# A change to a kernel

A Trainium2 kernel in raw Bass. Each change is traced through the code before it is run; then its result is given, and at the end why.

## The inputs

From the reference program:

~~~python
D_MODEL = 1024
BATCH = 1
SEQ = 512
DEPTH = 1
DEC_BATCH = 1
DEC_SEQ = 512
PAST_LEN = 128
GRID_W = 64
HA = 4
DK_A = 128
DV_A = 128
CONV_K = 5
CHUNK = 64
HB = 8
DH_B = 64
WIN_ROWS = 8
WIN_COLS = 16
N_EXPERTS = 16
EC_FACTOR = 2
D_EXPERT = 2048
RMS_EPS = 1e-6
N_MOD = 6
A_QKV_W = HA * DK_A * 2 + HA * DV_A
A_Z_W = HA * DV_A
A_W = HA * DV_A
B_W = HB * DH_B
IN_WIDTHS = (A_QKV_W, A_Z_W, 2 * HA, 2 * HA, B_W, B_W, B_W, D_MODEL, D_MODEL)
IN_WIDTH = sum(IN_WIDTHS)
kernel_name = "hybrid_deltanet_natten_ec_moe_encoder"
_drawn_inputs = setup_inputs
def setup_inputs(seed: int = 0) -> dict:
    key = jax.random.key(seed)
    ks = jax.random.split(key, 24)
    nrm = lambda k, shp, s: jax.random.normal(k, shp, jnp.float32) * s
    dt = jnp.exp(jax.random.uniform(ks[10], (DEPTH, 2, HA), jnp.float32,
                                    minval=float(np.log(1e-3)), maxval=float(np.log(1e-1))))
    return {
        "x_prompt": nrm(ks[0], (BATCH, SEQ, D_MODEL), 1.0),
        "x_sample": nrm(ks[1], (DEC_BATCH, DEC_SEQ, D_MODEL), 1.0),
        "c_prompt": nrm(ks[2], (BATCH, D_MODEL), 1.0),
        "c_sample": nrm(ks[3], (DEC_BATCH, D_MODEL), 1.0),
        "w_ada": nrm(ks[4], (DEPTH, D_MODEL, N_MOD * D_MODEL), D_MODEL ** -0.5),
        "b_ada": nrm(ks[5], (DEPTH, N_MOD * D_MODEL), 0.02),
        "norm1_g": 1.0 + nrm(ks[6], (DEPTH, D_MODEL), 0.02),
        "w_in": nrm(ks[7], (DEPTH, D_MODEL, IN_WIDTH), D_MODEL ** -0.5),
        "conv_w": nrm(ks[8], (DEPTH, CONV_K, A_QKV_W), CONV_K ** -0.5),
        "a_log": jnp.log(jax.random.uniform(ks[9], (DEPTH, 2, HA), jnp.float32, minval=1.0, maxval=16.0)),
        "dt_bias": dt + jnp.log(-jnp.expm1(-dt)),
        "gn_w": 1.0 + nrm(ks[11], (DEPTH, DV_A), 0.02),
        "rpb": nrm(ks[12], (DEPTH, HB, 2 * WIN_ROWS - 1, 2 * WIN_COLS - 1), 0.02),
        "w_oa": nrm(ks[13], (DEPTH, A_W, D_MODEL), A_W ** -0.5),
        "w_ob": nrm(ks[14], (DEPTH, B_W, D_MODEL), B_W ** -0.5),
        "w_out": nrm(ks[15], (DEPTH, D_MODEL, D_MODEL), D_MODEL ** -0.5),
        "norm2_g": 1.0 + nrm(ks[16], (DEPTH, D_MODEL), 0.02),
        "w_router": nrm(ks[17], (DEPTH, D_MODEL, N_EXPERTS), D_MODEL ** -0.5),
        "w_gate": nrm(ks[18], (DEPTH, N_EXPERTS, D_MODEL, D_EXPERT), D_MODEL ** -0.5),
        "w_up": nrm(ks[19], (DEPTH, N_EXPERTS, D_MODEL, D_EXPERT), D_MODEL ** -0.5),
        "w_down": nrm(ks[20], (DEPTH, N_EXPERTS, D_EXPERT, D_MODEL), D_EXPERT ** -0.5),
        "final_g": 1.0 + nrm(ks[21], (D_MODEL,), 0.02),
    }
def setup_inputs(seed=0):
    import zlib
    import numpy as np
    out = dict(_drawn_inputs(seed))
    spreads = {}
    factors = {'norm1_g': 3.298, 'gn_w': 4.468, 'rpb': 7.283, 'norm2_g': 2.814, 'final_g': 2.756}
    for name, (base, spread) in spreads.items():
        noise = np.random.default_rng([zlib.crc32(name.encode()), seed]).standard_normal(out[name].shape)
        drawn = base * np.exp(spread * noise) if base else spread * noise
        out[name] = __import__('jax').numpy.asarray(drawn.astype(out[name].dtype))
    for name, factor in factors.items():
        out[name] = (out[name] * factor).astype(out[name].dtype)
    return out
~~~

## The kernel

This version passes the check below. Parts that the changes do not touch are left out, as marked.

~~~python
from contextlib import ExitStack
import concourse.bass as bass
from concourse import mybir
F32 = mybir.dt.float32
F32R = mybir.dt.float32r
U32 = mybir.dt.uint32
ALU = mybir.AluOpType
ACT = mybir.ActivationFunctionType
AX_X = mybir.AxisListType.X
P = 128
D_MODEL = 1024
SEQ = 512
GROUPS = 2
TOK = GROUPS * SEQ
KD = D_MODEL // P
TPG = SEQ // P
NT = TOK // P
GRID_W = 64
ROWS = SEQ // GRID_W
# ... lines 20 to 22 left out
CHUNK = 64
NCHUNK = SEQ // CHUNK
HB = 8
# ... lines 26 to 40 left out
ADA_BLOCK = 512
ADA_FIRST = 2 * D_MODEL // ADA_BLOCK
ADA_TILES = ADA_BLOCK // P
EARLY_TILES = (3 * HB * DH + 2 * D_MODEL) // P
GATE_TILE = 3 * HB * DH // P
BETA, CUM, ECUM, BECUM, EREST, LOGD, ETOT = range(7)
NQ = 8
VB, VN1, VC = 0, 16, 24
VROWS = 40
CROWS = 12 * CONV_K + 1
LEVELS = 6
WCOLS = 48
RPB_C = 2 * WIN_COLS - 1
RPB_R = 2 * WIN_ROWS - 1
# ... lines 55 to 62 stand in the diff
    def did(self, ins):
        ins.then_inc(self.sem, 1)
        self.n += 1
    def settle(self):
        self.eng.wait_ge(self.sem, self.before + self.n)
    def do(self, ins):
        self.did(ins)
        self.settle()
def bcast(ap, axis, n):
    ap = ap.unsqueeze(axis)
    shape = list(ap.shape)
    shape[axis] = n
    return ap.to_broadcast(shape)
def prime(eng, *sems):
    for sem in sems:
        eng.sem_inc(sem, 1)
def shared_buffers(nc, ctx):
    def sb(name, shape, dt=F32):
        return ctx.enter_context(nc.sbuf_tensor(name, shape, dt))
# ... lines 82 to 87 left out
    m["sc"] = sb("sc", [P, KD, GROUPS])
# ... lines 89 to 91 left out
def first_buffers(nc, ctx, m):
    def sb(name, shape):
        return ctx.enter_context(nc.sbuf_tensor(name, shape, F32))
    def sem(name):
        return ctx.enter_context(nc.semaphore(name))
    first = {"levelmask": sb("levelmask", [P, 2, LEVELS, CHUNK]), "posmask": sb("posmask", [P, 2, CHUNK]),
             "uptoc": sb("uptoc", [P, 2, CHUNK]), "identc": sb("identc", [P, CHUNK]),
             "cqkv": sb("cqkv", [P, 2, 3, SEQ])}
    spare = m["hT"][:, :, :].rearrange("p k t -> p (k t)")
    ends = [0, HB * RPB_RUN, HB * RPB_RUN + BIAS_W, HB * RPB_RUN + BIAS_W + TOK, HB * RPB_RUN + BIAS_W + TOK + SEQ]
    rel, outside, cz, on = [spare[:, ends[i]:ends[i + 1]] for i in range(4)]
# ... lines 103 to 106 left out
    both = first["cqkv"][:, :, :, :].rearrange("p i b c -> p (i b c)")
    first["qT"] = [both[:, 0:TOK].rearrange("p (g t) -> p g t", g=GROUPS)]
    first["kT"] = [both[:, TOK:2 * TOK].rearrange("p (g t) -> p g t", g=GROUPS)]
    first["vT"] = both[:, 2 * TOK:3 * TOK].rearrange("p (g t) -> p g t", g=GROUPS)
# ... lines 111 to 115 left out
    first["v_in"] = sem("v_in")
# ... lines 117 to 127 left out
def load_tile(eng, a, wraw, w_in, tile):
    w = a["w_in"].rearrange("a (k p) n -> p (a k) n", p=P)
    c = proj_column(tile)
    eng.dma_start(wraw[tile % 4], w[:, :, c:c + P]).then_inc(w_in[tile % 4], 16)
def load_unit(eng, conv_dram, first, n):
    h, g = divmod(n, GROUPS)
    src = conv_dram.rearrange("(w p) t -> p w t", p=P)[:, 4 * h:4 * h + 4, g * SEQ:(g + 1) * SEQ]
    eng.dma_start(first["cqkv"][:, n % 2, :, :], src[:, 0:3, :]).then_inc(first["cqkv_in"][n % 2], 16)
def load_z(eng, conv_dram, first, n):
    h, g = divmod(n, GROUPS)
    src = conv_dram.rearrange("(w p) t -> p w t", p=P)[:, 4 * h + 3, g * SEQ:(g + 1) * SEQ]
    eng.dma_start(first["cz"][:, n % 2, :], src).then_inc(first["cz_in"][n % 2], 16)
def phase_front(nc, a, m, ps, conv_dram, early_dram, mod_dram, first):
# ... lines 141 to 148 left out
    with ExitStack() as ctx:
        def sb(name, shape, dt=F32):
            return ctx.enter_context(nc.sbuf_tensor(name, shape, dt))
        sems = []
        def sem(name):
            sems.append(nc.alloc_semaphore(name))
            return sems[-1]
# ... lines 156 to 160 left out
        rows = sb("rows", [VROWS, P])
# ... lines 162 to 189 left out
        same = sb("same", [P, P])
# ... lines 191 to 257 left out
        with nc.Block() as block:
            @block.sync
            def _(sp):
# ... lines 261 to 270 left out
                for dst, src in (
                    (rows[VB:VB + 16, :], a["b_ada"][:, 0:2 * D_MODEL].rearrange("a (r c) -> (a r) c", c=P)),
                    (rows[VN1:VN1 + 8, :], a["norm1_g"].rearrange("a (r c) -> (a r) c", c=P)),
                    (rows[VC:VC + 16, :], a["c"].rearrange("a (r c) -> (a r) c", c=P)),
                    (crows[0:60, :], a["conv_w"].rearrange("a t (r c) -> (a t r) c", c=P)),
                    (crows[60:61, :], a["gn_w"]),
                ):
                    sp.dma_start(dst, src).then_inc(vec_in, 16)
# ... lines 279 to 304 left out
                for tile in range(PROJ_TILES):
# ... lines 306 to 318 left out
                    if 8 <= tile < 8 + REL_LOADS:
# ... lines 320 to 323 left out
                        src = bass.AP(a["rpb"].tensor, RPB_FRONT - 15 * c - 8, [[HB * RPB_LEN, ROWS], [RPB_LEN, HB], [1, RPB_RUN]])
                        sp.dma_start(first["rel"][8 * c:8 * c + 8, :, :], src).then_inc(first["rel_in"], 16)
# ... lines 326 to 345 left out
            def _(pool):
                st = Steps(pool, pool_step)
                st.did(pool.memset(m["ident"][:, :], 0.0))
# ... lines 349 to 356 left out
                pool.affine_select(out=m["ident"][:, :], in_=m["ident"][:, :], compare_op=ALU.not_equal, fill=1.0,
# ... lines 358 to 362 left out
                st.did(pool.memset(m["upto"][0:CHUNK, 0, CHUNK:P], 0.0))
                st.did(pool.memset(m["upto"][CHUNK:P, 1, 0:CHUNK], 0.0))
                for c in range(2):
                    own = slice(c * CHUNK, (c + 1) * CHUNK)
# ... lines 367 to 372 left out
                pool.tensor_copy(sc32[:, :, 0:GROUPS], m["sc"][:, :, :]).then_inc(sc32_done, 1)
# ... lines 374 to 404 left out
                    if normed(tile):
                        for g in range(GROUPS):
                            j = norm_index(tile, g)
                            u = GROUPS * tile + g
                            pool.wait_ge(silu_done, n_conv[u] + 1)
                            if j >= 2:
                                pool.wait_ge(norm_ps, j - 1)
                            pool.tensor_tensor(sq[j % 2][:, :], out[u % 4][:, :], out[u % 4][:, :], ALU.mult).then_inc(sq_done, 1)
                pool.wait_ge(msq_done, 2)
                pool.tensor_tensor(m["rqk"][:, :, :, :].rearrange("p h b t -> p (h b t)"), msq[:, :, :, :].rearrange("p h b t -> p (h b t)"),
                                   m["neghalf"][:, 0:1].to_broadcast([P, 2 * HA * NT]),
                                   ALU.pow).then_inc(rqk_done, 1)
                outside = first["outside"]
                pool.wait_ge(smallT_ps, GROUPS)
# ... lines 419 to 427 stand in the diff
                                       pattern=[[slope, x1 - x0], [0, 8]], channel_multiplier=cm).then_inc(outside_done, 1)
            @block.tensor
            def _(pe):
                def ada_piece(q):
                    part, k = divmod(q, KD)
                    bank = (7, 5, 6)[part]
                    pe.wait_ge(ada_in[ADA_SLOT[q]], 16 * ADA_COUNT[q])
                    for b in range(4):
                        mm = pe.matmul(ps[32 * b:32 * b + 32, bank, :], sc32[:, k, :], ada[ADA_SLOT[q]][:, b * ADA_BLOCK:(b + 1) * ADA_BLOCK],
                                       start=(k == 0), stop=(k == KD - 1))
                    mm.then_inc(ada_ps, 1)
                def turn_x(n):
                    g, k = divmod(n, KD)
# ... lines 441 to 444 left out
                    for t in range(TPG):
                        mm = pe.transpose(ps[:, 1 + n % XT_BANKS, t * P:(t + 1) * P], xt[:, g * TPG + t, k * P:(k + 1) * P],
                                          m["ident"][:, :])
# ... lines 448 to 500 left out
                pe.transpose(ps[:, 0, 0:VROWS], rows[:, :], m["ident"][0:VROWS, 0:VROWS])
                pe.transpose(ps[:, 0, P:P + CROWS], crows[:, :], m["ident"][0:CROWS, 0:CROWS]).then_inc(vec_ps, 1)
# ... lines 503 to 514 left out
                for j in range(4):
                    mm = pe.transpose(ps[:, 0, j * P:(j + 1) * P], modrow[:, j * P:(j + 1) * P], m["ident"][:, :])
# ... lines 517 to 531 left out
            def _(act):
                st = Steps(act, act_step)
                act.wait_ge(vec_ps, 1)
                act.activation(m["sc"][:, :, :], ps[:, 0, VC:VC + 16].rearrange("p (g k) -> p k g", g=GROUPS),
                               ACT.Silu).then_inc(vec_sb, 1)
                act.activation(m["vecT"][:, :], ps[:, 0, 0:VROWS], ACT.Copy).then_inc(vec_sb, 1)
                act.activation(m["convT"][:, :], ps[:, 0, P:P + CROWS], ACT.Copy).then_inc(vec_sb, 1)
# ... lines 539 to 544 left out
                def keep_x(g):
                    for n in range(KD * g + 1, KD * (g + 1), 2):
                        act.wait_ge(xT_ps, n + 1)
                        act.activation(hT[:, n % KD, g * SEQ:(g + 1) * SEQ], ps[:, 1 + n % XT_BANKS, :], ACT.Copy).then_inc(xT_act, 1)
# ... lines 549 to 552 left out
                def split(tile):
# ... lines 554 to 556 left out
                    act.activation(whi[tile % 3][:, :, :], wraw[tile % 4], ACT.Copy).then_inc(whi_done, 1)
                def take(u):
                    tile, g = divmod(u, GROUPS)
                    act.wait_ge(proj_ps, u + 1)
                    if convolved(tile):
# ... lines 562 to 564 left out
                        act.activation(pre[:, c % 2, 2:SEQ + 2], ps[:, u % 4, :], ACT.Copy).then_inc(taken, 1)
                    else:
# ... lines 567 to 572 left out
                        else:
                            act.activation(out[u % 4][:, :].rearrange("p (c r) -> p r c", r=ROWS),
                                           ps[:, u % 4, :].rearrange("p (r c) -> p r c", r=ROWS), ACT.Copy,
# ... lines 576 to 580 left out
                def keep_small(g):
                    act.wait_ge(smallT_ps, g + 1)
                    act.wait_ge(ssq_done, NT)
                    act.activation(smallT[:, g, :], ps[:, 7, :], ACT.Copy).then_inc(smallT_sb, 1)
# ... lines 585 to 610 left out
                act.activation(modrow[:, :], ps[:, 7, :], ACT.Copy).then_inc(modrow_sb, 1)
# ... lines 612 to 635 left out
            def _(dve):
# ... lines 637 to 716 left out
                def compact():
                    dve.wait_ge(mask_full, 1)
                    for c in range(2):
                        own = slice(c * CHUNK, (c + 1) * CHUNK)
                        dve.tensor_copy(first["levelmask"][own, :, :, :], fullmask[own, :, :, own]).then_inc(mask_taken, 1)
                        sd.did(dve.tensor_copy(first["uptoc"][own, :, :], m["upto"][own, :, own]))
                        sd.did(dve.tensor_copy(first["identc"][own, :], m["ident"][own, own]))
                dve.wait_ge(consts, 2)
                for d in range(2):
                    for c in range(2):
                        own = slice(c * CHUNK, (c + 1) * CHUNK)
                        sd.did(dve.tensor_scalar(first["posmask"][own, d, :], m["upto"][own, 1 - d, own], -BIG, BIG,
                                                 ALU.mult, ALU.add))
                dve.tensor_reduce(sel[:, :], m["ident"][:, :].rearrange("p (b i) -> p i b", b=4)[:, 0:4 * HA, :], AX_X,
# ... lines 731 to 766 left out
                        dve.wait_ge(norm_ps, NORMS)
                        ss = ps[:, 4, 0:2 * HA * NT].rearrange("p (h b t) -> p h b t", h=HA, b=2)
                        dve.tensor_scalar(msq[:, :, 0, :], ss[:, :, 0, :], EPS, float(DK), ALU.add, ALU.mult).then_inc(msq_done, 1)
                        dve.tensor_scalar(msq[:, :, 1, :], ss[:, :, 1, :], EPS, None, ALU.add).then_inc(msq_done, 1)
                        dve.wait_ge(brow_in, 16 * 8)
                        for part in range(2):
                            dve.wait_ge(ada_ps, KD * (part + 2))
                            dve.tensor_tensor(brow[:, part, :], ps[:, 5 + part, :], brow[:, part, :], ALU.add).then_inc(mod_done, 1)
                dve.wait_ge(rqk_done, 1)
        nc.clear_and_free_semaphores(sems)
        nc.all_engine_barrier()
def load_pair(eng, early_dram, first, h):
    v = early_dram[0:GATE_TILE * P, :].rearrange("(b h p) (g t) -> b h p g t", p=P, b=3, g=GROUPS)
    eng.dma_start(first["qT"][h % 2], v[0, h]).then_inc(first["qk_in"][h % 2], 16)
# ... lines 781 to 787 stand in the diff
def phase_deltanet(nc, a, m, ps, conv_dram, early_dram, first):
    NU = HA * GROUPS
    LV = LEVELS - 1
    NC1 = NCHUNK - 1
    tab, rqk = m["tab"], m["rqk"]
    levelmask, posmask, uptoc, identc = first["levelmask"], first["posmask"], first["uptoc"], first["identc"]
    cqkv, cz = first["cqkv"], first["cz"]
    HALVES = [slice(0, CHUNK), slice(CHUNK, P)]
    HW = TPG * CHUNK
    with ExitStack() as ctx:
        def sb(name, shape, dt=F32):
            return ctx.enter_context(nc.sbuf_tensor(name, shape, dt))
        sems = []
        def sem(name):
            sems.append(nc.alloc_semaphore(name))
            return sems[-1]
        vnew = [sb(f"vnew{d}", [P, TPG, P]) for d in range(2)]
        wT = [sb(f"wT{d}", [P, TPG, 2, CHUNK]) for d in range(2)]
# ... lines 806 to 815 left out
        gsum = [sb(f"gsum{d}", [P, TPG, CHUNK]) for d in range(2)]
        dec = [sb(f"dec{d}", [P, TPG, CHUNK]) for d in range(2)]
        xb = [sb(f"xb{d}", [P, TPG, CHUNK]) for d in range(2)]
        xq = [[sb(f"xq{i}{d}", [P, 2, TPG, CHUNK]) for d in range(2)] for i in range(2)]
        inv = [sb(f"inv{d}", [P, 2, TPG, CHUNK]) for d in range(2)]
        state = [spare[:, 4 * SEQ + d * TOK:4 * SEQ + (d + 1) * TOK].rearrange("p (i c) -> p i c", i=NCHUNK) for d in range(2)]
# ... lines 822 to 825 left out
        on = first["on"]
# ... lines 827 to 871 left out
        def chunks(d):
            return range(NCHUNK) if d == 0 else range(NCHUNK - 1, -1, -1)
# ... lines 874 to 881 left out
        with nc.Block() as block:
# ... lines 883 to 896 left out
            def _(pool):
                def times(dst, src, quantity, n, d):
                    return pool.tensor_tensor(dst[:, :, :], src[:, :, :], bcast(tab[:, quantity, tiles(n), head(n, d)], 2, P), ALU.mult)
# ... lines 900 to 905 left out
                def make_gsum(n):
                    if n >= 1:
                        pool.wait_ge(row_ps, 2 * n)
                    for d in range(2):
                        pool.tensor_tensor(gsum[d][:, :, :], bcast(uptoc[:, d, :], 1, TPG),
                                           bcast(tab[:, LOGD, tiles(n), head(n, d)], 2, CHUNK), ALU.mult).then_inc(gsum_done, 1)
# ... lines 912 to 923 left out
                def make_inv0(n, d, side):
                    i = n % 2
                    if side == 0:
# ... lines 927 to 929 left out
                        src = xb[d][:, :, :]
                    else:
                        pool.wait_ge(xq_sb[d], n + 1)
                        src = xq[i][d][:, 0, :, :]
                    pool.tensor_tensor(inv[d][:, side, :, :], src, bcast(levelmask[:, (d + side) % 2, 0, :], 1, TPG),
# ... lines 935 to 963 left out
            def _(pe):
                ident = m["ident"][:, :]
                def turn(dst, src, done):
                    for t in range(TPG):
                        mm = pe.transpose(ps[:, dst, t * P:(t + 1) * P], src[:, t, :], ident)
                    mm.then_inc(done, 1)
                def token_major(dst, n, b, done):
                    for t in range(TPG):
                        mm = pe.transpose(ps[:, dst, t * P:(t + 1) * P], cqkv[:, n % 2, b, t * P:(t + 1) * P], ident)
# ... lines 973 to 987 left out
                def rows(n):
# ... lines 989 to 993 left out
                    for d in range(2):
                        for half in HALVES:
                            mm = pe.matmul(ps[half, 2 + d, 0:HW], m["ones"][half, 0:CHUNK], gsum[d][half, :, :], start=True, stop=True)
# ... lines 997 to 1005 left out
                def gram(n, i):
# ... lines 1007 to 1009 left out
                    for t in range(TPG):
                        for half in HALVES:
                            mm = pe.matmul(ps[half, 4 + 2 * i, t * CHUNK:(t + 1) * CHUNK], (knT, qnT)[i][:, t, half], knT[:, t, half],
# ... lines 1013 to 1018 left out
                def small_turns(dst, lo, src):
                    for t in range(TPG):
                        for half in HALVES:
                            mm = pe.matmul(ps[half, dst, lo + t * CHUNK:lo + (t + 1) * CHUNK], src[half, t, :], identc[half, :],
# ... lines 1023 to 1034 left out
                def y(n, lv, d):
# ... lines 1036 to 1040 left out
                    for t in range(TPG):
                        for half in HALVES:
                            mm = pe.matmul(ps[half, d, t * CHUNK:(t + 1) * CHUNK], xq[n % 2][d][half, 0, t, :], inv[d][half, 0, t, :],
# ... lines 1044 to 1047 left out
                def upd(n, lv, d):
# ... lines 1049 to 1055 left out
                    for t in range(TPG):
                        for half in HALVES:
                            cols = slice(t * CHUNK, (t + 1) * CHUNK)
# ... lines 1059 to 1063 left out
                def uw(n):
# ... lines 1065 to 1072 left out
                    for d in range(2):
                        pe.wait_ge(kbe_done, 2 * n + d + 1)
                        for t in range(TPG):
                            for i, half in enumerate(HALVES):
                                mm = pe.matmul(ps[:, 4 + 2 * d + i, t * CHUNK:(t + 1) * CHUNK], kbe[d][half, t, :], inv[d][half, 1, t, :],
                                               start=True, stop=True)
                        mm.then_inc(w_ps[d], 1)
                def scan_ws(n, i):
                    for d in range(2):
                        t, half = place(chunks(d)[i])
                        pe.wait_ge(state_done[d], n * NC1 + i)
                        pe.matmul(ps[half, 5 + 2 * d, 0:P], wT[d][:, t, half.start // CHUNK, :], state[d][:, i, :],
# ... lines 1085 to 1113 left out
                rows(0)
# ... lines 1115 to 1123 left out
                for n in range(NU):
                    more = n + 1 < NU
                    for lv in range(LV):
# ... lines 1127 to 1136 left out
                        if lv == LV - 1 and more:
                            rows(n + 1)
# ... lines 1139 to 1143 left out
                    for i in range(1, NCHUNK):
# ... lines 1145 to 1171 left out
            def _(act):
# ... lines 1173 to 1176 left out
                def channels(n):
                    for i, dst in enumerate((knT, qnT)):
# ... lines 1179 to 1181 left out
                        act.activation(dst[:, :, :], ps[:, i, :], ACT.Copy).then_inc(chn_sb, 1)
                def qe_turned(n):
                    for d in range(2):
# ... lines 1185 to 1187 left out
                        act.activation(qeT[n % 2][d][:, :, :], ps[:, d, :], ACT.Copy).then_inc(qeT_sb, 1)
                def xq_turned(n, d):
# ... lines 1190 to 1192 left out
                    act.activation(xq[n % 2][d][:, :, :, :].rearrange("p s t c -> p (s t c)"), ps[:, (2, 4)[d], :], ACT.Copy).then_inc(xq_sb[d], 1)
# ... lines 1194 to 1206 left out
                for n in range(NU):
# ... lines 1208 to 1210 left out
                    for lv in range(1, LV):
                        for d in range(2):
                            act.wait_ge(invT_ps[d], n * (LV - 1) + lv)
                            act.activation(inv[d][:, 1, :, :], bank(5 + 2 * d), ACT.Copy).then_inc(invT_sb[d], 1)
                    for d in range(2):
# ... lines 1216 to 1221 left out
                        act.activation(vnew[d][:, :, :], ps[:, d, :], ACT.Copy).then_inc(u_sb[d], 1)
                    for d in range(2):
                        act.wait_ge(w_ps[d], n + 1)
                        for i in range(2):
                            act.activation(wT[d][:, :, i, :], bank(4 + 2 * d + i), ACT.Copy).then_inc(w_sb[d], 1)
# ... lines 1227 to 1234 left out
            def _(dve):
                def normalize(dst, b, src, n, done):
                    h = n // GROUPS
                    dve.tensor_tensor(dst[:, :, :], ps[:, src, :].rearrange("p (t c) -> p t c", t=TPG),
# ... lines 1239 to 1258 left out
                def differences(n):
                    for d in range(2):
# ... lines 1261 to 1263 left out
                        for t in range(TPG):
                            tt = n % GROUPS * TPG + t
                            dve.scalar_tensor_tensor(out=dec[d][:, t, :], in0=ps[:, 2 + d, t * CHUNK:(t + 1) * CHUNK],
                                                     scalar=tab[:, CUM, tt, head(n, d):head(n, d) + 1], in1=posmask[:, d, :],
                                                     op0=ALU.subtract, op1=ALU.add).then_inc(diff_done, 1)
                def make_x(n, d):
# ... lines 1270 to 1273 left out
                    for t in range(TPG):
                        tt = n % GROUPS * TPG + t
                        ins = dve.scalar_tensor_tensor(out=xb[d][:, t, :], in0=ps[:, 4, t * CHUNK:(t + 1) * CHUNK],
# ... lines 1277 to 1309 left out
                for n in range(NU):
# ... lines 1311 to 1338 left out
                    for i in range(NCHUNK):
# ... lines 1340 to 1363 left out
                                make_qk(n + 1, 0)
                            if i == 6:
                                make_x(n + 1, 1)
                    if more:
                        make_qk(n + 1, 1)
                mean_square(NU - 1)
                normed_out(NU - 1)
                gated_out(NU - 1)
        nc.clear_and_free_semaphores(sems)
        nc.all_engine_barrier()
def phase_attention(nc, a, m, ps, early_dram, first, late):
    NW = PAIRS * GROUPS * 2 * TPG
    PER_PAIR = NW // PAIRS
    GTILES = 2 * KD
# ... lines 1378 to 1386 stand in the diff
        def sb(name, shape, dt=F32):
            return ctx.enter_context(nc.sbuf_tensor(name, shape, dt))
        def sem(name):
            return ctx.enter_context(nc.semaphore(name))
        bias = sb("bias", [P, 2, BIAS_W])
        qk1 = sb("qk1", [P, 2, GROUPS, SEQ])
# ... lines 1393 to 1405 stand in the diff
        ghi = [sb(f"ghi{i}", [P, KD, P], F32R) for i in range(2)]
        glo = [sb(f"glo{i}", [P, KD, P], F32R) for i in range(2)]
        gates_out = sb("gates_out", [P, GROUPS, SEQ])
        gst = [gates_out[:, g, :] for g in range(GROUPS)]
        wg_in = first["wg_in"]
        ghi_done = sem("ghi_done")
        glo_done = sem("glo_done")
        gate_ps = sem("gate_ps")
        gate_sb = sem("gate_sb")
        gate_out = [sem(f"gate_out{g}") for g in range(GROUPS)]
# ... lines 1416 to 1421 stand in the diff
        low_done = sem("low_done")
        exp_done = sem("exp_done")
        pT_ps = sem("pT_ps")
        pT_sb = sem("pT_sb")
        pv_ps = sem("pv_ps")
        rden_done = sem("rden_done")
        scaled = sem("scaled")
        ob_done = sem("ob_done")
        def unit(w):
            h, r = divmod(w, PER_PAIR)
            g, r = divmod(r, 2 * TPG)
# ... lines 1433 to 1439 stand in the diff
        V_AT = {0: (0, 0), 1: (0, 1)}
        for h in range(PAIRS):
            OUT_AT[PER_HEADS * h + 6] = (h, 0)
            OUT_AT[PER_HEADS * h + 10] = (h, 1)
            if h + 1 < PAIRS:
                V_AT[PER_HEADS * h + 7] = (h + 1, 0)
                V_AT[PER_HEADS * h + 11] = (h + 1, 1)
        SLOTS = NPAIR + 3
        with nc.Block() as block:
            @block.sync
            def _(sp):
                load_gate(sp, a, first, 1)
                load_pair(sp, early_dram, first, 1)
                for tile in range(2, GTILES):
                    sp.wait_ge(glo_done, tile - 1)
                    load_gate(sp, a, first, tile)
                    h = tile // 4 + 1
                    if tile % 4 == 2 and h < PAIRS:
                        sp.wait_ge(vt_ps, GROUPS * h)
                        load_v(sp, early_dram, first, h)
                    if tile % 4 == 1 and 2 <= h < PAIRS:
                        sp.wait_ge(s_ps, PER_PAIR * (h - 1))
                        load_pair(sp, early_dram, first, h)
                sp.wait_ge(gate_out[0], 16 * (KD + 1))
                load_merge_gate(sp, early_dram, late, 0)
                sp.wait_ge(glo_done, GTILES - 1)
# ... lines 1466 to 1471 stand in the diff
                            pool.wait_ge(sc_done, PER_PAIR * h - (1 - hp))
                        for kind, (x0, x1) in enumerate(KINDS):
                            nx = x1 - x0
                            src = rel[:, 2 * h + hp, x0 * RPB_R:x1 * RPB_R]
                            at = slice(KIND_AT[kind], KIND_AT[kind] + nx * 8)
                            pool.tensor_tensor(bias[:, hp, at].rearrange("p (x r) -> p x r", r=8),
                                               src.rearrange("p (x r) -> p x r", r=RPB_R)[:, :, 0:8],
                                               outside[:, at].rearrange("p (x r) -> p x r", r=8),
                                               ALU.subtract).then_inc(bias_done, 1)
            @block.tensor
            def _(pe):
                ident = m["ident"][:, :]
                products = iter(range(GUNITS * TERMS))
                def gates(count):
                    for _ in range(count):
                        u, r = divmod(next(products), TERMS)
                        k, term = divmod(r, 3)
                        tile, g = divmod(u, GROUPS)
                        if r == 0:
                            pe.wait_ge(glo_done, tile + 1)
                            if u >= 2:
                                pe.wait_ge(gate_sb, u - 1)
                        w = (ghi, ghi, glo)[term][tile % 2][:, k, :]
                        x = (hh, hl, hh)[term][:, k, g * SEQ:(g + 1) * SEQ]
                        mm = pe.matmul(ps[:, u % 2, :], w, x, start=(r == 0), stop=(r == TERMS - 1))
                        if r == TERMS - 1:
# ... lines 1498 to 1504 stand in the diff
                        mm = pe.transpose(ps[:, 6 + g, t * P:(t + 1) * P], vT[:, g, t * P:(t + 1) * P], ident)
# ... lines 1506 to 1537 stand in the diff
                        scores(2 * s)
                        scores(2 * s + 1)
                    if 2 <= s < NPAIR + 2:
                        values(s - 2)
                    if s in V_AT:
                        turn_v(*V_AT[s])
                    if 1 <= s < NPAIR + 1:
                        turn(2 * s - 2)
                        turn(2 * s - 1)
                    if s < NPAIR:
                        gates(TERMS)
                assert not list(products)
            @block.scalar
            def _(act):
                gates_v = early_dram[GATE_TILE * P:, :].rearrange("(j p) t -> j p t", p=P)
                def split(tile):
                    act.wait_ge(wg_in[tile % 2], 16 * (tile // 2 + 1))
                    if tile >= 2:
                        act.wait_ge(gate_ps, GROUPS * (tile - 1))
                    act.activation(ghi[tile % 2][:, :, :], wg[tile % 2][:, :, :], ACT.Copy).then_inc(ghi_done, 1)
                def keep_gate(u):
                    tile, g = divmod(u, GROUPS)
                    act.wait_ge(gate_ps, u + 1)
                    if tile >= 1:
                        act.wait_ge(gate_out[g], 16 * tile)
                    act.activation(gst[g], ps[:, u % 2, :], ACT.Copy).then_inc(gate_sb, 1)
                    act.wait_ge(gate_sb, u + 1)
                    act.dma_start(gates_v[tile][:, g * SEQ:(g + 1) * SEQ], gst[g]).then_inc(gate_out[g], 16)
                def keep_probs(v):
                    h, g, hp, t = unit(v)
# ... lines 1568 to 1574 stand in the diff
                    if w >= 2:
                        act.wait_ge(pT_ps, w - 1)
                    if w >= 4:
                        act.wait_ge(rden_done, w - 3)
                    act.activation(pr[:, w % 2, 0:width(t)], sc[:, w % 2, 0:width(t)], ACT.Exp, scale=-1.0,
                                   bias=low[:, w % 2:w % 2 + 1],
                                   accum_out=den[:, w % 4:w % 4 + 1]).then_inc(exp_done, 1)
                split(0)
                for s in range(SLOTS):
                    if 1 <= s < NPAIR + 1:
                        keep_gate(s - 1)
                    if s in V_AT:
                        h, g = V_AT[s]
# ... lines 1588 to 1594 stand in the diff
                    if s < NPAIR:
                        expose(2 * s)
                        expose(2 * s + 1)
                        if s % 2 == 0 and s // 2 + 1 < GTILES:
                            split(s // 2 + 1)
                for g in range(GROUPS):
                    act.wait_ge(gate_out[g], 16 * GTILES)
            @block.vector
            def _(dve):
                def split(tile):
                    dve.wait_ge(ghi_done, tile + 1)
                    dve.tensor_tensor(glo[tile % 2][:, :, :], wg[tile % 2][:, :, :], ghi[tile % 2][:, :, :].bitcast(F32),
                                      ALU.subtract).then_inc(glo_done, 1)
                def biased(w):
                    h, g, hp, t = unit(w)
                    n = width(t)
                    if g == 0 and t == 0:
                        dve.wait_ge(bias_done, 6 * h + 3 * (hp + 1))
                    dve.wait_ge(s_ps, w + 1)
                    if w >= 2:
                        dve.wait_ge(exp_done, w - 1)
                    at = KIND_AT[KIND_OF[t]]
                    dve.tensor_tensor(sc[:, w % 2, 0:n], ps[:, 2 + w % 2, 0:n], bias[:, hp, at:at + n],
                                      ALU.subtract).then_inc(sc_done, 1)
                    dve.wait_ge(sc_done, w + 1)
                    dve.tensor_reduce(low[:, w % 2:w % 2 + 1], sc[:, w % 2, 0:n], AX_X, ALU.min).then_inc(low_done, 1)
                def scale(v):
                    h, g, hp, t = unit(v)
                    n = width(t)
# ... lines 1624 to 1628 left out
                    dve.tensor_scalar(pr[:, v % 2, 0:n], pr[:, v % 2, 0:n], rden[:, v % 4:v % 4 + 1], None, ALU.mult).then_inc(scaled, 1)
# ... lines 1630 to 1645 left out
FW = D_EXPERT // QUARTERS
FT = FW // P
HALF = KD * FW // 2
TURNS = [("u", 0), ("g", 1), ("u", 1), ("d", 0), ("g", 2), ("u", 2), ("d", 1), ("g", 3), ("u", 3), ("d", 2), ("g", 0), ("d", 3)]
TURNS_LAST = TURNS[:10] + TURNS[11:]
RAW_SLOTS = 8
def load_half(eng, a, raw, raw_in, e, kind, n, half, slot, ahead=0):
    w = a[{"g": "w_gate", "u": "w_up", "d": "w_down"}[kind]].rearrange("a e (k p) n -> p (a e) k n", p=P)[:, ahead:]
    if kind == "d":
        k, k0 = FT // 2, n * FT + half * (FT // 2)
        src = w[:, bass.ds(e, 1), k0:k0 + k, :]
    else:
        k, k0 = KD // 2, half * (KD // 2)
        src = w[:, bass.ds(e, 1), k0:k0 + k, n * FW:(n + 1) * FW]
    eng.dma_start(raw[slot].rearrange("p (k n) -> p k n", k=k), src.rearrange("p e k n -> p (e k) n")).then_inc(raw_in[slot], 16)
def load_widen(eng, a, late, j):
    raw, got = late["wj_raw"][j % 2], late["wj_in"][j % 2]
    col = slice(j * P, (j + 1) * P)
    eng.dma_start(raw[:, 0:HA, :], a["w_oa"].rearrange("a (k p) n -> p (a k) n", p=P)[:, :, col]).then_inc(got, 16)
    eng.dma_start(raw[:, HA:KD, :], a["w_ob"].rearrange("a (k p) n -> p (a k) n", p=P)[:, :, col]).then_inc(got, 16)
def load_merge_gate(eng, early_dram, late, job):
    j, g = divmod(job, GROUPS)
    gates_v = early_dram[GATE_TILE * P:, :].rearrange("(b j p) t -> p b j t", p=P, b=2)
    eng.dma_start(late["graw"][job % 3][:, :, :], gates_v[:, :, j, g * SEQ:(g + 1) * SEQ]).then_inc(late["graw_in"][job % 3], 16)
# ... lines 1670 to 1673 left out
        def sb(name, shape, dt=F32):
            return ctx.enter_context(nc.sbuf_tensor(name, shape, dt))
# ... lines 1676 to 1693 left out
def phase_out(nc, a, m, ps, late, early_dram, mod_dram, x2_dram, h2_dram, raw, raw_in, split):
# ... lines 1695 to 1702 left out
    with ExitStack() as ctx:
        def sb(name, shape, dt=F32):
            return ctx.enter_context(nc.sbuf_tensor(name, shape, dt))
        def sem(name):
            return ctx.enter_context(nc.semaphore(name))
# ... lines 1708 to 1720 left out
        first = sb("first_token", [NR, 1])
# ... lines 1722 to 1776 left out
        with nc.Block() as block:
# ... lines 1778 to 1870 left out
            def _(pe):
                ident = m["ident"][:, :]
                def three(out, lhs, rhs, start, stop):
                    for i, (x, y) in enumerate(((0, 0), (0, 1), (1, 0))):
# ... lines 1875 to 1902 left out
                def route(t):
# ... lines 1904 to 1908 left out
                    for k in range(KD):
                        mm = pe.transpose(ps[:, 4 + k // 4, (k % 4) * P:(k % 4 + 1) * P],
                                          h2[:, t % 2, k * P:(k + 1) * P], ident)
# ... lines 1912 to 1929 left out
                for t in range(TPG):
                    pe.wait_ge(probs_done, TPG + t + 1)
                    mm = pe.transpose(ps[0:NR, 0, t * P:(t + 1) * P], probs[:, t, :, :].rearrange("p g e -> p (g e)"), ident)
# ... lines 1933 to 1939 left out
            def _(act):
                def high(i):
                    if i < KD:
# ... lines 1943 to 1945 left out
                        act.activation(whi[i % 2][:, :, :], wj_raw[i % 2], ACT.Copy).then_inc(whi_done, 1)
                    else:
# ... lines 1948 to 1953 left out
                        act.activation(whi[t % 2][:, :, :], tokens(t), ACT.Copy).then_inc(whi_done, 1)
# ... lines 1955 to 1958 left out
                for p in range(4 * GROUPS):
                    g, q = divmod(p, 4)
                    act.activation(a_hi[:, 2 * q:2 * q + 2, g * SEQ:(g + 1) * SEQ], part(aT, p), ACT.Copy).then_inc(ahi_done, 1)
                high(1)
                for r in range(JOBS):
                    sigmoid(r)
                    if r in WOUT_AT:
                        i = WOUT_AT[r]
                        act.wait_ge(wout_in[i], 16)
                        act.activation(wout_hi[:, 2 * i:2 * i + 2, :], wout[:, 2 * i:2 * i + 2, :], ACT.Copy).then_inc(wouthi_done, 1)
# ... lines 1969 to 1972 left out
                for t in range(NT + 1):
                    if t + 2 < NT:
                        high(KD + t + 2)
                    if t < NT:
# ... lines 1977 to 1983 left out
                        act.activation(h2T[t % 2], ps[:, 4:6, :].rearrange("p b (k c) -> p (b k) c", c=P),
                                       ACT.Copy).then_inc(h2T_sb, 1)
# ... lines 1986 to 1991 left out
            def _(dve):
                def low(i):
                    dve.wait_ge(whi_done, i + 1)
                    src = wj_raw[i % 2] if i < KD else tokens(i - KD)
                    dve.tensor_tensor(wlo[i % 2][:, :, :], src, whi[i % 2][:, :, :].bitcast(F32), ALU.subtract).then_inc(wlo_done, 1)
# ... lines 1997 to 2012 left out
                for r in range(JOBS):
# ... lines 2014 to 2021 left out
                    if r in WOUT_AT:
                        i = WOUT_AT[r]
                        rows = slice(2 * i, 2 * i + 2)
                        dve.wait_ge(wouthi_done, i + 1)
                        dve.tensor_tensor(wout_lo[:, rows, :], wout[:, rows, :], wout_hi[:, rows, :].bitcast(F32),
# ... lines 2027 to 2086 left out
def phase_experts(nc, a, m, ps, x2_dram, h2_dram, raw, raw_in, y):
# ... lines 2088 to 2090 left out
    at = {turn: 2 * i for i, turn in enumerate(TURNS)}
    with ExitStack() as ctx:
        def sb(name, shape, dt=F32):
            return ctx.enter_context(nc.sbuf_tensor(name, shape, dt))
        def sem(name):
            return ctx.enter_context(nc.semaphore(name))
# ... lines 2097 to 2144 left out
        def loop(eng, body):
            with eng.Fori(0, NE - 1) as e:
# ... lines 2147 to 2153 left out
        def multiplied(eng, e, x):
            eng.wait_ge(half_done, e * NH + (NH + FIRST + x + 1))
        with nc.Block() as block:
# ... lines 2157 to 2218 left out
            def _(pe):
                ident = m["ident"][:, :]
                pe.sem_inc(half_done, NH)
                prime(pe, hidT_ps)
                def turn_tokens(half, bank, landed):
                    pe.wait_ge(xe_in, landed)
                    for k in range(4):
                        mm = pe.transpose(ps[:, bank, k * P:(k + 1) * P], xe[:, (4 * half + k) * P:(4 * half + k + 1) * P], ident)
                    mm.then_inc(xeT_ps, 1)
                def three(out, lhs, rhs, start, stop):
                    for i, (x, y) in enumerate(((0, 0), (0, 1), (1, 0))):
# ... lines 2230 to 2246 left out
                def body(e, last):
                    def turn_hidden(n):
# ... lines 2249 to 2252 left out
                        for f in range(FT):
                            mm = pe.transpose(ps[:, 4, f * P:(f + 1) * P], hid[:, n % 2, f * P:(f + 1) * P], ident)
# ... lines 2255 to 2297 left out
            def _(act):
                prime(act, silu_done)
                SQUARES = {LAST - 4: (0, 1, 2, 3), LAST - 3: (4, 5), LAST - 2: (6, 7)}
                def square(t, src, landed):
# ... lines 2302 to 2305 left out
                    act.activation(junk, src, ACT.Square, accum_out=ssq[:, t:t + 1]).then_inc(ssq_done, 1)
                def tokens(half, bank, count):
                    act.wait_ge(xeT_ps, count)
                    act.activation(xeT[:, 0, 4 * half:4 * half + 4, :], ps[:, bank, :], ACT.Copy).then_inc(xeT_high, 1)
                def high(e, x):
# ... lines 2311 to 2313 left out
                    act.activation(whigh[(FIRST + x) % PART_SLOTS][:, :], raw[slot], ACT.Copy).then_inc(high_done, 1)
# ... lines 2315 to 2325 left out
                def body(e, last):
                    count = 2 * len(turns(last))
                    for x in range(count):
# ... lines 2329 to 2336 left out
                        if t is not None:
                            act.wait_ge(hidT_ps, 1 + e * QUARTERS + t + 1)
                            if t >= 2:
                                multiplied(act, e, at["d", t - 2] + 1)
                            else:
                                multiplied(act, e, at["d", t + 2] + 1 - NH)
                            act.activation(hidT[:, t % 2, 0, :, :], ps[:, 4, :], ACT.Copy).then_inc(hidT_high, 1)
                        if half == 0 and (kind, n) == ("d", 2) and not last:
                            multiplied(act, e, at["u", 3] + 1)
# ... lines 2346 to 2357 left out
            def _(dve):
# ... lines 2359 to 2364 left out
                def norm(t, dst, src, done):
                    dve.wait_ge(rinv_done, t + 1)
                    dve.wait_ge(fg_in, 16)
                    dve.scalar_tensor_tensor(out=dst, in0=src, scalar=rinv[:, t:t + 1], in1=fg,
# ... lines 2369 to 2428 left out
def build(nc, a, y):
# ... lines 2430 to 2432 left out
    conv_dram = nc.dram_tensor("conv_dram", (4 * A_W, TOK), F32).ap()
    early_dram = nc.dram_tensor("early_dram", (EARLY_TILES * P, TOK), F32).ap()
    with ExitStack() as outer:
        ps = outer.enter_context(nc.psum_tensor("ps", [P, 8, 512], F32))
        m = {}
        for name, shape, dt in (("ident", [P, P], F32), ("neghalf", [P, 16], F32), ("gate2", [P, D_MODEL], F32),
# ... lines 2439 to 2488 left out
~~~

## The check

Each version is built for the chip and then run in the instruction-level simulator with its race detector on. The run must end, and the outputs must be finite and agree with the reference within bounds. A version can fail by a data race, a semaphore race, a deadlock, NaN or inf, wrong values, a read of memory that it has not written, or a refusal by the build. The simulator fills memory that was never written with NaN and refuses most reads of bytes that still belong to an earlier tile.

## Change 1, to the kernel above

~~~diff
--- before.py
+++ after.py
@@ -55,8 +55,10 @@
 RPB_FRONT = 15 * RPB_R + 7 + 8
 RPB_RUN = WCOLS * RPB_R
 RPB_LEN = RPB_FRONT + RPB_RUN
-KEY_TILES = [(0, 2), (0, 3), (1, 4), (2, 4)]
-BIAS_W = 896
+KEYS = [(0, 192), (64, 320), (192, 448), (320, 512)]
+BLOCKS = [(0, 64), (0, 128), (0, 128), (0, 64)]
+VALUE_TILES = [(0, 1), (1, 2), (2, 3), (3, 4)]
+BIAS_W = 640
 class Steps:
     def __init__(self, eng, sem, before=0):
         self.eng, self.sem, self.before, self.n = eng, sem, before, 0
@@ -419,9 +421,9 @@
                 pool.wait_ge(hl_done, GROUPS * KD)
                 pool.memset(outside[:, :], 0.0).then_inc(outside_done, 1)
                 for step, (lo, hi, x0, x1, base, slope, cm) in enumerate((
-                        (0, 16, 16, 48, 7 - 64, 8, -1), (0, 16, 32, 48, 184, -8, 1),
-                        (256, 0, 0, 48, 7 - 64, 8, -1), (256, 0, 0, 48, 184, -8, 1),
-                        (640, 0, 0, 16, 7 - 64, 8, -1), (640, 0, 0, 32, 184, -8, 1))):
+                        (0, 16, 16, 40, 7 - 64, 8, -1), (0, 16, 32, 40, 184, -8, 1),
+                        (192, 8, 8, 40, 7 - 64, 8, -1), (192, 8, 8, 40, 184, -8, 1),
+                        (448, 8, 8, 16, 7 - 64, 8, -1), (448, 8, 8, 32, 184, -8, 1))):
                     pool.wait_ge(outside_done, step + 1)
                     part = outside[:, lo + (x0 - hi) * 8:lo + (x1 - hi) * 8]
                     pool.affine_select(out=part, in_=part, compare_op=ALU.is_ge, fill=BIG, base=base + slope * x0,
@@ -781,7 +783,11 @@
     eng.dma_start(first["kT"][h % 2], v[1, h]).then_inc(first["qk_in"][h % 2], 16)
 def load_v(eng, early_dram, first, h):
     v = early_dram[0:GATE_TILE * P, :].rearrange("(b h p) (g t) -> b h p g t", p=P, b=3, g=GROUPS)
-    eng.dma_start(first["vT"], v[2, h]).then_inc(first["v_in"], 16)
+    src = v[2, h]
+    for g in range(GROUPS):
+        ends = src[:, g, :].rearrange("p (b c) -> p b c", c=CHUNK)[:, 0:NCHUNK:NCHUNK - 1, :]
+        eng.dma_start(first["vT"][:, g, 0:P].rearrange("p (b c) -> p b c", c=CHUNK), ends).then_inc(first["v_in"], 16)
+    eng.dma_start(first["vT"][:, :, P:], src[:, :, CHUNK:SEQ - CHUNK]).then_inc(first["v_in"], 16)
 def load_gate(eng, a, first, tile):
     w = a["w_in"].rearrange("a (k p) n -> p (a k) n", p=P)
     eng.dma_start(first["wg"][tile % 2], w[:, :, OFF_GA + tile * P:OFF_GA + (tile + 1) * P]).then_inc(first["wg_in"][tile % 2], 16)
@@ -1378,9 +1384,9 @@
     GUNITS = GTILES * GROUPS
     TERMS = 3 * KD
     PER_SLOT = GUNITS * TERMS // NW
-    KINDS = [(16, 48), (0, 48), (0, 32)]
+    KINDS = [(16, 40), (8, 40), (8, 32)]
     KIND_OF = [0, 1, 1, 2]
-    KIND_AT = [0, 256, 640]
+    KIND_AT = [0, 192, 448]
     hh, hl = m["hh"], m["hl"]
     rel, outside = first["rel"], first["outside"]
     with ExitStack() as ctx:
@@ -1393,13 +1399,13 @@
         first["qT"].append(qk1[:, 0, :, :])
         first["kT"].append(qk1[:, 1, :, :])
         qT, kT, vT = first["qT"], first["kT"], first["vT"]
-        vtok = sb("vtok", [P, GROUPS, TPG, P])
-        sc = sb("scores", [P, 2, 3 * P])
+        vtok = sb("vtok", [P, GROUPS, TPG + 1, P])
+        sc = sb("scores", [P, 2, 2 * P])
         low = sb("low", [P, 2])
-        pr = sb("pr", [P, 2, 3 * P])
+        pr = sb("pr", [P, 2, 2 * P])
         den = sb("den", [P, 4])
         rden = sb("rden", [P, 4])
-        pT = sb("pT", [P, 2, 3 * P])
+        pT = sb("pT", [P, 2, 2 * P])
         sb("kept_for_otok", [P, GROUPS, TPG, P])
         wg = first["wg"]
         sb("same_offset_g", [P, 104])
@@ -1416,6 +1422,7 @@
         qk_in, v_in = first["qk_in"], first["v_in"]
         bias_done = sem("bias_done")
         vt_ps = sem("vt_ps")
+        v_zero = sem("v_zero")
         vtok_sb = sem("vtok_sb")
         s_ps = sem("s_ps")
         sc_done = sem("sc_done")
@@ -1433,7 +1440,7 @@
             t, hp = divmod(r, 2)
             return h, g, hp, t
         def width(t):
-            return (KEY_TILES[t][1] - KEY_TILES[t][0]) * P
+            return KEYS[t][1] - KEYS[t][0]
         NPAIR = NW // 2
         PER_HEADS = PER_PAIR // 2
         OUT_AT = {}
@@ -1466,6 +1473,10 @@
                 load_widen(sp, a, late, 0)
             @block.gpsimd
             def _(pool):
+                pool.memset(vtok[CHUNK:P, :, 0, :], 0.0).then_inc(v_zero, 1)
+                pool.wait_ge(v_zero, 1)
+                pool.memset(vtok[0:CHUNK, :, TPG, :], 0.0).then_inc(v_zero, 1)
+                pool.wait_ge(v_zero, 2)
                 for h in range(PAIRS):
                     for hp in range(2):
                         if h >= 1:
@@ -1498,7 +1509,7 @@
                             mm.then_inc(gate_ps, 1)
                 def turn_v(h, g):
                     if g == 0:
-                        pe.wait_ge(v_in, 16 * (h + 1))
+                        pe.wait_ge(v_in, 48 * (h + 1))
                     if h >= 1:
                         pe.wait_ge(ob_done, GROUPS * (h - 1) + g + 1)
                     for t in range(TPG):
@@ -1506,32 +1517,33 @@
                     mm.then_inc(vt_ps, 1)
                 def scores(w):
                     h, g, hp, t = unit(w)
-                    k0, k1 = KEY_TILES[t]
+                    k0, k1 = KEYS[t]
                     if w % PER_PAIR == 0:
                         pe.wait_ge(qk_in[h % 2], 32 * (h // 2 + 1))
                     if w >= 2:
                         pe.wait_ge(sc_done, w - 1)
                     rows = slice(hp * DH, (hp + 1) * DH)
                     pe.matmul(ps[:, 2 + w % 2, 0:width(t)], qT[h % 2][rows, g, t * P:(t + 1) * P],
-                              kT[h % 2][rows, g, k0 * P:k1 * P], start=True, stop=True).then_inc(s_ps, 1)
+                              kT[h % 2][rows, g, k0:k1], start=True, stop=True).then_inc(s_ps, 1)
                 def turn(w):
                     h, g, hp, t = unit(w)
                     pe.wait_ge(scaled, w + 1)
                     if w >= 2:
                         pe.wait_ge(pT_sb, w - 1)
-                    for i in range(width(t) // P):
-                        mm = pe.transpose(ps[:, 4 + w % 2, i * P:(i + 1) * P], pr[:, w % 2, i * P:(i + 1) * P], ident)
+                    for i, at in enumerate(BLOCKS[t]):
+                        mm = pe.transpose(ps[:, 4 + w % 2, i * P:(i + 1) * P], pr[:, w % 2, at:at + P], ident)
                     mm.then_inc(pT_ps, 1)
                 def values(pair):
                     h, g, _, t = unit(2 * pair)
-                    k0, k1 = KEY_TILES[t]
+                    if pair == 0:
+                        pe.wait_ge(v_zero, 2)
                     pe.wait_ge(vtok_sb, GROUPS * h + g + 1)
                     pe.wait_ge(pT_sb, 2 * pair + 2)
-                    for i in range(k1 - k0):
+                    for i, tile in enumerate(VALUE_TILES[t]):
                         for hp in range(2):
                             rows = slice(hp * DH, (hp + 1) * DH)
-                            mm = pe.matmul(ps[rows, 6 + g, t * P:(t + 1) * P], vtok[:, g, k0 + i, rows],
-                                           pT[:, hp, i * P:(i + 1) * P], start=(i == 0), stop=(i == k1 - k0 - 1))
+                            mm = pe.matmul(ps[rows, 6 + g, t * P:(t + 1) * P], vtok[:, g, tile, rows],
+                                           pT[:, hp, i * P:(i + 1) * P], start=(i == 0), stop=(i == 1))
                     mm.then_inc(pv_ps, 1)
                 for s in range(SLOTS):
                     if s < NPAIR:
@@ -1568,7 +1580,7 @@
                     act.wait_ge(pT_ps, v + 1)
                     if v >= 2:
                         act.wait_ge(pv_ps, v // 2)
-                    act.activation(pT[:, v % 2, 0:width(t)], ps[:, 4 + v % 2, 0:width(t)], ACT.Copy).then_inc(pT_sb, 1)
+                    act.activation(pT[:, v % 2, :], ps[:, 4 + v % 2, 0:2 * P], ACT.Copy).then_inc(pT_sb, 1)
                 def expose(w):
                     h, g, hp, t = unit(w)
                     act.wait_ge(low_done, w + 1)
@@ -1588,7 +1600,9 @@
                         act.wait_ge(vt_ps, GROUPS * h + g + 1)
                         if h >= 1:
                             act.wait_ge(pv_ps, PER_HEADS * (h - 1) + (g + 1) * TPG)
-                        act.activation(vtok[:, g, :, :], ps[:, 6 + g, :], ACT.Copy).then_inc(vtok_sb, 1)
+                        act.activation(vtok[0:CHUNK, g, 0, :], ps[0:CHUNK, 6 + g, 0:P], ACT.Copy)
+                        act.activation(vtok[CHUNK:P, g, TPG, :], ps[CHUNK:P, 6 + g, 0:P], ACT.Copy)
+                        act.activation(vtok[:, g, 1:TPG, :], ps[:, 6 + g, P:], ACT.Copy).then_inc(vtok_sb, 1)
                     if 1 <= s < NPAIR + 1:
                         keep_probs(2 * s - 2)
                         keep_probs(2 * s - 1)
~~~

### Trace

1. The diff, hunk by hunk.
- Constants: `KEYS`, `BLOCKS` and `VALUE_TILES` replace `KEY_TILES`; `BIAS_W` goes from 896 to 640.
- Front, pool: column ranges and offsets of the six `affine_select` steps on `outside`.
- `load_v`: three DMAs per head pair, each adding 16 to `v_in`, with `vT` reordered.
- Attention: `KINDS` and `KIND_AT`.
- Buffers: `vtok` has 5 tiles; `sc`, `pr` and `pT` have 256 columns.
- New semaphore `v_zero`; `width` comes from `KEYS`.
- Pool: two memsets of parts of `vtok`.
- PE: `turn_v` waits for 48(h+1); `scores`, `turn` and `values` are reindexed (banks 2/3, 4/5, 6/7).
- ACT: `keep_probs` copies 256 columns; the `vtok` copy becomes three copies with one increment.

2. Do the key ranges cover every window? `out` is stored as `(c r)`, so a token is column*8 + row, with 64 columns. The select bounds give a window of q-8 to q+7, clamped at the edges.
- Tile 0 (columns 0 to 15) needs columns 0 to 22. `(0,192)` is columns 0 to 23.
- Tile 1 (16 to 31) needs 8 to 38. `(64,320)` is 8 to 39.
- Tile 2 (32 to 47) needs 24 to 54. `(192,448)` is 24 to 55.
- Tile 3 (48 to 63) needs 40 to 63. `(320,512)` is exactly that.

Widths are 192, 256, 256 and 192, all within the 256 columns of `sc` and `pr`.

3. Does the mask match? Local x is key column minus query base plus 16.
- Kind 0 has x 16..40, 24*8 = 192 elements at 0. Kind 1 has x 8..40, 256 at 192. Kind 2 has x 8..32, 192 at 448, ending at 640 = `BIAS_W`.
- The first select uses base -57 + 8x - p >= 0, so x >= 8 + p//8. The second uses 184 - 8x + p >= 0, so x <= 23 + p//8.
- Kind 0's upper test starts at x=32: `lo + (32-16)*8` = 128 to 192. Queries below 8 therefore keep x 16..31, the clamped window.
- Kind 2's lower test covers x 8..15, at 448 to 512. Queries with p//8 above 8 keep x from 16, again the clamp.
- The pattern counts x1-x0 by 8 equal each slice length.
- `bias` reads `rel[..., x0*15:x1*15]`, at most 40*15, inside the run of 48*15. Three increments per hp remain, so `6*h + 3*(hp+1)` still counts right.

4. The move of `outside`, `cz` and `on` inside `hT`. `rel` takes 8*48*15 = 5760. The old end was 5760+896+1024+512 = 8192, exactly KD*TOK. The new end is 7936. `cz` moves from 6656 to 6400, its start still in row k=6 but now in group 0. Could an early z load overwrite live `hT`? `outside` is written only after `pool.wait_ge(hl_done, GROUPS * KD)`. The first call of `load_z` is in omitted lines. Its source in `conv_dram` is a projection result, and those projections work from the hh/hl parts made out of `hT`. No printed line shows a conflict.

5. `load_v` contents.
- `ends` has 8 blocks of 64, slice 0:8:7 gives blocks 0 and 7: keys 0..63 and 448..511. The destination `vT[:, g, 0:P]` is [P,2,64], the same shape.
- The third DMA moves keys 64..447, 384 elements, into `vT[:, :, P:]`, also 384. All 512 columns of both groups are written.
- Dim 0 is the partition on the SBUF side and the last dim is contiguous, so the operands are legal.

6. Can `v_in` be met early? Three DMAs give 48 per head pair. `pe.wait_ge(v_in, 48 * (h + 1))` asks for the full sum of all issued. The load for h waits for `vt_ps` >= 2h, which follows both transposes of h-1, so no later increment can fill an earlier count. Head pair 0 is loaded in omitted lines; three DMAs follow from any call of `load_v`. The last count is 192 with four pairs.

7. `vtok` after `turn_v`. PSUM columns 0:128 of bank 6+g hold keys 0..63 on partitions 0..63 and keys 448..511 on 64..127. The copies keep the partitions: tile 0 gets the lower half, tile 4 the upper, tiles 1 to 3 get keys 64..191, 192..319, 320..447. The remaining halves are `vtok[64:P,:,0,:]` and `vtok[0:64,:,4,:]`, exactly the two memsets. ACT never writes those halves, so zeros last for all head pairs.

8. Products.
- t=0: `pr` 0..127 (keys 0..127) with tile 0, where keys 64..127 meet zeros; then 64..191 (keys 64..191) with tile 1. Each key counts once.
- t=1: keys 64..191 with tile 1, 192..319 with tile 2.
- t=2: keys 192..319 and 320..447 with tiles 2 and 3.
- t=3: local 0..127 is keys 320..447, tile 3; local 64..191 is keys 384..511, tile 4, whose lower half is zero, leaving 448..511.

The highest column read in a 192-wide `pr` is 191, so nothing stale or NaN meets a zero.

9. `keep_probs` reads 256 columns of bank 4+v%2; `turn` always writes both blocks, 0..255. `values` reads `pT` at 0 and 128. Accumulation is start at i=0, stop at i=1; the two hp halves lie in different quadrants, so one start does not clear the other's bits, as the Trainium skill's PSUM page describes. Each t finishes before the next start.

10. Three ACT copies, one increment. Could PE read tile 0 or write bank 6+g before the first two copies end? PE waits for `vtok_sb` >= 2h+g+1, raised by the third. The PSUM page states that the ScalarE queue is strict FIFO and that an engine-attached update fires on completion, so the third copy's completion follows the other two. The printed `ins = dve.scalar_tensor_tensor` in a loop suggests a last-only increment on another engine, though its tail is omitted. Some doubt about the detector remains. Overwriting for h>=1 waits for `pv_ps` >= 8(h-1)+4(g+1) ahead of all three.

11. The memsets. Both raise `v_zero`, and PE waits for 2 at pair 0, before the first read. The pool then goes on to `bias`; it waits on nothing that PE makes before `v_zero`, so no cycle forms. The partition starts 64 and 0 are legal, and the memory is SBUF.

12. Space. `vtok` adds 1024 bytes; `sc`, `pr` and `pT` drop 1024 each, `bias` 2048: a net drop of 4096. Other buffers in this phase shift, but they are reached by handle in the printed lines.

13. Weighing. Index maps, mask, counts and coverage all close. The riskiest new access is PE's read of `vtok` tiles 0 and 4, closed by `vtok_sb` on the last in-order ACT copy and by `pe.wait_ge(v_zero, 2)`. Residual risk is the detector's view of the two unmarked copies and the hidden z load. The forecast is that the version passes.

Verdict before the run: it passes the check (chance of passing: 84 in 100).

### Result

The version passed the check. It also gave the right result on a Trainium2 chip.

## Why change 1 passed

A near version failed with a data race:

~~~text
RaceCondition: Serialization hazard (Pool instruction with Q7 core 0 writing SBUF partitions 64-79 then Pool instruction with Q7 core 4 writing SBUF partitions 64-79): the earlier instruction is Pool instruction #238 and engine Pool is only synchronized with Pool instructions through #237 when the current instruction issues; two Q7 cores both reading, or both writing, the same 16 SBUF partitions at the same time can corrupt data and hang the Pool engine (seen on trn2 hardware). Make the Pool engine wait for the earlier instruction's completion before it issues the current one.
Earlier instruction:
[cut]
~~~

From that version to this one:

~~~diff
--- before.py
+++ after.py
@@ -1475,5 +1475,7 @@
             def _(pool):
                 pool.memset(vtok[CHUNK:P, :, 0, :], 0.0).then_inc(v_zero, 1)
+                pool.wait_ge(v_zero, 1)
                 pool.memset(vtok[0:CHUNK, :, TPG, :], 0.0).then_inc(v_zero, 1)
+                pool.wait_ge(v_zero, 2)
                 for h in range(PAIRS):
                     for hp in range(2):
~~~

The tightest place is the hand-over on Pool from the new memsets to the first bias subtraction. `pool.memset(vtok[CHUNK:P, :, 0, :], 0.0)` starts at partition 64, so core 0 writes 64-79. The bias `tensor_tensor` starts at partition 0, so core 4 writes 64-79. For h = 0 the `sc_done` wait is skipped, so only the two `v_zero` waits stand between the first memset and the subtraction. `pool.wait_ge(v_zero, 1)` already holds Pool until the first memset completes, and `pool.wait_ge(v_zero, 2)` holds the subtraction until both do.

The near version lacks both waits. Its message names core 0 and then core 4, both writing 64-79, with Pool synchronized only through #237 and the earlier write being #238. The later instruction is likely the first bias subtraction, since the second memset starts at 0, spans 64 partitions and never reaches 64-79.

The rule that decides comes from the message: two Q7 cores must not both read or both write the same 16 partitions at once. The Trainium skill's GPSIMD page adds that consecutive Pool instructions are no barrier between cores.

The two memsets share no partitions, since cores 0-3 serve 64-127 and then 0-63, so they need no wait between them for this rule. `pool.wait_ge(v_zero, 1)` still completes the first memset before anything later on Pool, so by this reading either wait alone would close the hazard. No version with only one of them was run.

The trace in hindsight. The forecast was right. Steps 2, 3, 7 and 8 decided the values, and their ranges recount correctly: 192, 256, 256 and 192 keys, and a mask end of 640. Step 11 used `v_zero` only for PE's read and for cycles. It never compared the start partitions 64 and 0 of neighbouring Pool instructions, so the hazard that the near version met was left unexamined. Step 4 rested on the left-out z load and step 6 on the left-out first `load_v`. The simulator pass settles those doubts, and step 10's about the two unmarked copies, for its detector; on the chip the right result was observed.

To carry over. When Pool instructions are added at a start partition different from their Pool neighbours', map the Q7 cores from each operand's start and check that a completion wait or an explicit drain separates any two that put different cores on the same 16 partitions, both reading or both writing.
